# A change to a kernel

A Trainium2 kernel in Tile. Each change is traced through the code before it is run; then its result is given, and at the end why.

## The inputs

From the reference program:

~~~python
D_MODEL = 1024
BATCH = 1
SEQ = 512
DEPTH = 1
CHUNK = 64
Q_BLOCK = 128
N_MEM = 256
MIX_WIDTH = D_MODEL
FOX_WIDTH = MIX_WIDTH // 2
HGRN_WIDTH = MIX_WIDTH - FOX_WIDTH
FOX_HEAD_DIM = 64
FOX_HEADS = FOX_WIDTH // FOX_HEAD_DIM
HGRN_KEY_DIM = 128
HGRN_HEADS = HGRN_WIDTH // HGRN_KEY_DIM
HGRN_VAL_DIM = HGRN_WIDTH // HGRN_HEADS
X_HEADS = 4
X_HEAD_DIM = D_MODEL // X_HEADS
D_FF = 4 * D_MODEL
EPS = 1e-6
SPLITS = (FOX_WIDTH, FOX_WIDTH, FOX_WIDTH, FOX_HEADS, HGRN_WIDTH, HGRN_WIDTH, HGRN_WIDTH, HGRN_WIDTH)
IN_COLS = sum(SPLITS)
kernel_name = "hymba_fox_hgrn2_memory_block"
_drawn_inputs = setup_inputs
def setup_inputs(seed: int = 0) -> dict:
    key = jax.random.key(seed)
    ks = jax.random.split(key, 20)
    nrm = lambda k, shape, s: jax.random.normal(k, shape, jnp.float32) * s
    gain = lambda k, shape: 1.0 + 0.02 * jax.random.normal(k, shape, jnp.float32)
    return {
        "x": nrm(ks[0], (BATCH, SEQ, D_MODEL), 1.0),
        "mem": nrm(ks[1], (BATCH, N_MEM, D_MODEL), 1.0),
        "norm_mix_g": gain(ks[2], (DEPTH, D_MODEL)),
        "w_in": nrm(ks[3], (DEPTH, D_MODEL, IN_COLS), D_MODEL ** -0.5),
        "fox_f_bias": 1.0 + 0.1 * jax.random.normal(ks[4], (DEPTH, FOX_HEADS), jnp.float32),
        "hgrn_lb_logits": nrm(ks[5], (DEPTH + 1, HGRN_WIDTH), 0.1),
        "hgrn_norm_g": gain(ks[6], (DEPTH, HGRN_VAL_DIM)),
        "w_out": nrm(ks[7], (DEPTH, MIX_WIDTH, D_MODEL), MIX_WIDTH ** -0.5),
        "norm_x_g": gain(ks[8], (DEPTH, D_MODEL)),
        "norm_mem_g": gain(ks[9], (DEPTH, D_MODEL)),
        "w_xq": nrm(ks[10], (DEPTH, D_MODEL, D_MODEL), D_MODEL ** -0.5),
        "w_xkv": nrm(ks[11], (DEPTH, D_MODEL, 2 * D_MODEL), D_MODEL ** -0.5),
        "w_xo": nrm(ks[12], (DEPTH, D_MODEL, D_MODEL), D_MODEL ** -0.5),
        "norm_ff_g": gain(ks[13], (DEPTH, D_MODEL)),
        "w1": nrm(ks[14], (DEPTH, D_MODEL, D_FF), D_MODEL ** -0.5),
        "w2": nrm(ks[15], (DEPTH, D_FF, D_MODEL), D_FF ** -0.5),
        "final_norm_g": gain(ks[16], (D_MODEL,)),
    }
def setup_inputs(seed=0):
    import zlib
    import numpy as np
    out = dict(_drawn_inputs(seed))
    spreads = {}
    factors = {'norm_mix_g': 3.644,
     'fox_f_bias': 2.781,
     'hgrn_lb_logits': 8.0,
     'hgrn_norm_g': 6.769,
     'norm_x_g': 8.0,
     'norm_mem_g': 8.0,
     'norm_ff_g': 11.574,
     'final_norm_g': 8.212}
    for name, (base, spread) in spreads.items():
        noise = np.random.default_rng([zlib.crc32(name.encode()), seed]).standard_normal(out[name].shape)
        drawn = base * np.exp(spread * noise) if base else spread * noise
        out[name] = __import__('jax').numpy.asarray(drawn.astype(out[name].dtype))
    for name, factor in factors.items():
        out[name] = (out[name] * factor).astype(out[name].dtype)
    return out
~~~

## The kernel

This version passes the check below.

~~~python
from collections import deque
from contextlib import ExitStack
import concourse.bass as bass
import concourse.tile as tile
from concourse import mybir
from concourse._compat import with_exitstack
from concourse.masks import make_identity
F32 = mybir.dt.float32
R = mybir.dt.float32r
U8 = mybir.dt.uint8
AF = mybir.ActivationFunctionType
ALU = mybir.AluOpType
AX = mybir.AxisListType
P = 128
S = 512
NT = S // P
D = 1024
KC = D // P
M = 256
WT = 256
FH = 8
FD = 64
DFF = 4096
HG = 512
EPS = 1e-6
H1, H2, B0 = 1.6, 1.6, 3.0
GF = 5
WARM = 7
A1, A2 = 1.4, 1.2
X1, X2, X3, X4 = 1.5, 2.5, 1.5, 2.0
NEG = -3.0e38
@with_exitstack
def emit(
    ctx: ExitStack,
    tc: tile.TileContext,
    x: bass.AP,
    mem: bass.AP,
    norm_mix_g: bass.AP,
    w_in: bass.AP,
    fox_f_bias: bass.AP,
    hgrn_lb_logits: bass.AP,
    hgrn_norm_g: bass.AP,
    w_out: bass.AP,
    norm_x_g: bass.AP,
    norm_mem_g: bass.AP,
    w_xq: bass.AP,
    w_xkv: bass.AP,
    w_xo: bass.AP,
    norm_ff_g: bass.AP,
    w1: bass.AP,
    w2: bass.AP,
    final_norm_g: bass.AP,
    out: bass.AP,
):
    nc = tc.nc
    te, ve, ac, gp = nc.tensor, nc.vector, nc.scalar, nc.gpsimd
    x, mem, w_in, w_out = x[0], mem[0], w_in[0], w_out[0]
    w_xq, w_xkv, w_xo, w1, w2 = w_xq[0], w_xkv[0], w_xo[0], w1[0], w2[0]
    out = out[0]
    cp = ctx.enter_context(tc.tile_pool(name="cp", bufs=1))
    wrp = ctx.enter_context(tc.tile_pool(name="wrp", bufs=2))
    whp = ctx.enter_context(tc.tile_pool(name="whp", bufs=2))
    wlp = ctx.enter_context(tc.tile_pool(name="wlp", bufs=2))
    ap_ = ctx.enter_context(tc.tile_pool(name="ap", bufs=4))
    s4p = ctx.enter_context(tc.tile_pool(name="s4p", bufs=12))
    k4p = ctx.enter_context(tc.tile_pool(name="k4p", bufs=4))
    q2p = ctx.enter_context(tc.tile_pool(name="q2p", bufs=4))
    t3p = ctx.enter_context(tc.tile_pool(name="t3p", bufs=2))
    t2p = ctx.enter_context(tc.tile_pool(name="t2p", bufs=10))
    s3p = ctx.enter_context(tc.tile_pool(name="s3p", bufs=4))
    smp = ctx.enter_context(tc.tile_pool(name="smp", bufs=24))
    drp = ctx.enter_context(tc.tile_pool(name="drp", bufs=1, space=bass.MemoryType.DRAM))
    mmp = ctx.enter_context(tc.tile_pool(name="mmp", bufs=3, space=bass.MemoryType.PSUM))
    pvp = ctx.enter_context(tc.tile_pool(name="pvp", bufs=1, space=bass.MemoryType.PSUM))
    scp = ctx.enter_context(tc.tile_pool(name="scp", bufs=2, space=bass.MemoryType.PSUM))
    trp = ctx.enter_context(tc.tile_pool(name="trp", bufs=2, space=bass.MemoryType.PSUM))
    def act_tile(name):
        return ap_.tile([P, KC, S], R, tag="act", name=name)
    def s4(shape, name, dt=F32):
        return s4p.tile([P] + shape, dt, tag="s4", name=name)
    def k4(shape, name, dt=F32):
        return k4p.tile([P] + shape, dt, tag="k4", name=name)
    def q2(name):
        return q2p.tile([P, S], R, tag="q2", name=name)
    def t3(name):
        return t3p.tile([P, S], F32, tag="t3", name=name)
    def t2(name, dt=F32, shape=(S,)):
        return t2p.tile([P] + list(shape), dt, tag="t2", name=name)
    def sm(n, name):
        if n > 8:
            return s3p.tile([P, n], F32, tag="s3", name=name, padded_shape=[P, 32])
        return smp.tile([P, n], F32, tag="sm", name=name, padded_shape=[P, 8])
    def mm(name, shape=(S,)):
        return mmp.tile([P] + list(shape), F32, tag="mm", name=name)
    def pvt(name):
        return pvp.tile([P, S], F32, tag="pv", name=name)
    def sc(name, shape=(S,)):
        return scp.tile([P] + list(shape), F32, tag="sc", name=name)
    def tr(name, shape=(S,)):
        return trp.tile([P] + list(shape), F32, tag="tr", name=name)
    def f(a):
        return a.bitcast(F32)
    def panel(w, n0):
        return [(slice(0, WT), w[:, n0 : n0 + WT].rearrange("(k p) n -> p k n", p=P))]
    specs = []
    for n0 in (2056, 2312, 1544, 1800, 2568, 2824, 3080, 3336):
        specs.append(panel(w_in, n0))
    specs[4].append((slice(WT, WT + FH), w_in[:, 1536:1544].rearrange("(k p) n -> p k n", p=P)))
    for p in range(4):
        specs.append(
            [
                (slice(0, P), w_in[:, p * P : (p + 1) * P].rearrange("(k p) n -> p k n", p=P)),
                (slice(P, 2 * P), w_in[:, 512 + p * P : 512 + (p + 1) * P].rearrange("(k p) n -> p k n", p=P)),
            ]
        )
        if p % 2 == 0:
            specs.append(panel(w_in, 1024 + p // 2 * WT))
    for j in range(4):
        specs.append(panel(w_xkv, D + j * WT))
    for j in range(4):
        specs.append(panel(w_xkv, j * WT))
    for w in (w_out, w_xq, w_xo):
        for j in range(4):
            specs.append(panel(w, j * WT))
    NG = DFF // HG
    def up_panel(g, j):
        specs.append(panel(w1, g * HG + j * WT))
    def down_panels(g):
        for j in range(2):
            specs.append([(None, w2[g * HG : (g + 1) * HG, j * S : (j + 1) * S].rearrange("(k p) n -> p k n", p=P))])
    up_panel(0, 0)
    for g in range(NG):
        if g < NG - 1:
            up_panel(g, 1)
            up_panel(g + 1, 0)
        if g == NG - 2:
            up_panel(NG - 1, 1)
        down_panels(g)
    stream = []
    state = {"used": 0}
    def load_next(parts=2, between=None):
        i = len(stream)
        if i >= len(specs):
            return []
        spec = specs[i]
        wide = spec[0][0] is None
        nw = max(sl.stop for sl, _ in spec) if not wide else S
        shape = [P, 4, S] if wide else [P, KC, nw]
        pad = [P, 4, S + 2 * FH] if wide else [P, KC, WT + FH]
        hi = whp.tile(shape, R, tag="wh", name=f"wh{i}", padded_shape=pad)
        lo = wlp.tile(shape, R, tag="wl", name=f"wl{i}", padded_shape=pad)
        stream.append((hi, lo))
        nh, nk = shape[1] // 2, shape[1] // parts
        raws = []
        def part(q):
            ks = slice(q * nk, (q + 1) * nk)
            if q * nk % nh == 0:
                raws.append(wrp.tile([P, nh, shape[2]], F32, tag="wr", name=f"wr{i}{q}", padded_shape=[P, nh, pad[2]]))
            raw = raws[-1][:, q * nk % nh : q * nk % nh + nk, :]
            for sl, src in spec:
                nc.sync.dma_start(raw if wide else raw[:, :, sl], src[:, ks, :])
            if between is not None:
                between(q)
            def split():
                ac.activation(hi[:, ks, :], raw, AF.Copy)
                ve.tensor_tensor(lo[:, ks, :], raw, f(hi[:, ks, :]), ALU.subtract)
            return split
        return [part(q) for q in range(parts)]
    def next_panel():
        while len(stream) < min(state["used"] + 2, len(specs)):
            for split in load_next():
                split()
        r = stream[state["used"]]
        state["used"] += 1
        return r
    def chunk(t, k, sl):
        if isinstance(t, list):
            n = KC // len(t)
            return t[k // n][:, k % n, sl]
        return t[:, k, sl]
    def gemm_fm(ps, wt, col, ahi, alo, n=S, order=range(KC)):
        whi, wlo = wt
        sl = slice(col, col + P)
        for n_, k in enumerate(order):
            hi, lo = chunk(ahi, k, slice(0, n)), chunk(alo, k, slice(0, n))
            te.matmul(ps, whi[:, k, sl], hi, start=n_ == 0, stop=False)
            te.matmul(ps, whi[:, k, sl], lo, start=False, stop=False)
            te.matmul(ps, wlo[:, k, sl], hi, start=False, stop=n_ == KC - 1)
            yield 3 * n / 2400
    def gemm_tm(ps, wt, ahi, alo, tb, nk=KC):
        whi, wlo = wt
        sl = slice(tb * P, (tb + 1) * P)
        for k in range(nk):
            hi, lo = chunk(ahi, k, sl), chunk(alo, k, sl)
            te.matmul(ps, hi, whi[:, k, :], start=k == 0, stop=False)
            te.matmul(ps, hi, wlo[:, k, :], start=False, stop=False)
            te.matmul(ps, lo, whi[:, k, :], start=False, stop=k == nk - 1)
            yield 3 * whi.shape[2] / 2400
    class Fill:
        def __init__(self):
            self.q = deque()
            self.credit = 0.0
        def add(self, gen, name=None):
            self.q.append((gen, name))
        def step(self):
            gen, _ = self.q[0]
            try:
                return next(gen)
            except StopIteration:
                self.q.popleft()
                return 0.0
        def run(self, us):
            self.credit += us
            while self.credit > 0 and self.q:
                self.credit -= self.step()
            if not self.q:
                self.credit = 0.0
        def until(self, name):
            while any(n == name for _, n in self.q):
                self.credit -= self.step()
            self.credit = max(self.credit, 0.0)
    def zipped(a, b):
        for n, c in enumerate(a):
            yield c
            if n % 2 == 1:
                yield next(b, 0.0)
        yield from b
    def fill_rest(fl):
        while fl.q:
            yield fl.step()
    fill = Fill()
    def run_now(gen):
        for _ in gen:
            pass
    ctx.enter_context(tc.manual_schedule(engines={mybir.EngineType.PE}))
    ident = cp.tile([P, P], F32, name="ident")
    make_identity(nc, ident)
    xt = ap_.tile([P, NT, D], F32, tag="act", name="xt")
    gmr = t2("gmr", F32, (P,))[0:KC, :]
    ac.dma_start(gmr, norm_mix_g[0].rearrange("(k p) -> k p", p=P))
    def load_x(g):
        gs = slice(g * WT, (g + 1) * WT)
        nc.sync.dma_start(xt[:, :, gs], x[:, gs].rearrange("(t p) n -> p t n", p=P))
    load_x(0)
    first = load_next(4, lambda q: load_x(q + 1) if q < 3 else None)
    rows = t2("rows", F32, (P,))[0:33, :]
    for r, src in ((0, norm_x_g), (8, norm_mem_g), (16, norm_ff_g)):
        nc.sync.dma_start(rows[r : r + 8, :], src[0].rearrange("(k p) -> k p", p=P))
    nc.sync.dma_start(rows[24:25, :], hgrn_norm_g)
    nc.sync.dma_start(rows[25:33, :], hgrn_lb_logits.rearrange("r (k p) -> (r k) p", p=P))
    mhalf = cp.tile([P, 8], F32, name="mhalf")
    ve.memset(mhalf, -0.5)
    ones = cp.tile([P, 1], F32, name="ones")
    ve.memset(ones, 1.0)
    def rstd_of(ms, n, name, r=None):
        e = sm(n, name + "e")
        gp.tensor_scalar(e, ms, 1.0, EPS, op0=ALU.mult, op1=ALU.add)
        if r is None:
            r = sm(n, name)
        gp.tensor_tensor(r, e, mhalf[:, 0:n], op=ALU.pow)
        return r
    def norm_rows(t, name):
        ms = sm(2, name + "m")
        for i in range(2):
            junk = t2(f"{name}j{i}")
            ac.activation(junk, t[:, i * S : (i + 1) * S], AF.Square, scale=1.0 / 32.0, accum_out=ms[:, i : i + 1])
        ve.tensor_tensor(ms[:, 0:1], ms[:, 0:1], ms[:, 1:2], ALU.add)
        r = rstd_of(ms[:, 0:1], 1, name + "r")
        ve.tensor_scalar(t, t, r, None, op0=ALU.mult)
    def norm_T(src, g, hi, lo, n, name, also=None, cs=range(KC)):
        for c in cs:
            ps = tr(f"{name}t{c}", (n,))
            for tb in range(n // P):
                te.transpose(ps[:, tb * P : (tb + 1) * P], src(tb, c), ident)
            hc, lc = chunk(hi, c, slice(0, n)), chunk(lo, c, slice(0, n))
            ac.activation(hc, ps, AF.Identity, scale=g[:, c : c + 1])
            ve.scalar_tensor_tensor(lc, ps, g[:, c : c + 1], f(hc), op0=ALU.mult, op1=ALU.subtract)
            if also is not None:
                also(c, ps)
    mlev = (1, 2, 4, 8, 16, 32, 64)
    mku = cp.tile([P, 2, 7, 64], U8, name="mku")
    for half in range(2):
        mkf = t2(f"mkf{half}", F32, (7, 64))
        gp.memset(mkf, 1.0)
        for li, m in enumerate(mlev):
            v = mkf[:, li, :].rearrange("p (b m) -> p b m", m=m)
            nb = 64 // m
            o = half * m
            gp.affine_select(out=v, in_=v, compare_op=ALU.is_ge, fill=0.0, base=-o, pattern=[[-2 * m, nb], [0, m]], channel_multiplier=1)
            gp.affine_select(out=v, in_=v, compare_op=ALU.is_ge, fill=0.0, base=o + m - 1, pattern=[[2 * m, nb], [0, m]], channel_multiplier=-1)
        gp.tensor_copy(mku[:, half], mkf)
    tri = cp.tile([P, 2, P], F32, name="tri")
    gp.memset(tri, 1.0)
    gp.affine_select(out=tri[:, 0, :], in_=tri[:, 0, :], compare_op=ALU.is_ge, fill=0.0, base=0, pattern=[[1, P]], channel_multiplier=-1)
    hn_hi, hn_lo = act_tile("hn_hi"), act_tile("hn_lo")
    fb = cp.tile([P, FH], F32, name="fb")
    gp.dma_start(fb, fox_f_bias[0].partition_broadcast(P))
    xTd = drp.tile([4, P, 2, S], F32, name="xTd")
    park = {}
    ms0 = sm(NT, "ms0")
    xps = {}
    def x_T(c):
        xps[c] = (tr, sc, pvt)[(0, 0, 1, 1, 2, 0, 0, 1)[c]](f"xn{c}")
        for tb in range(NT):
            te.transpose(xps[c][:, tb * P : (tb + 1) * P], xt[:, tb, c * P : (c + 1) * P], ident)
    def x_hi(c):
        ac.activation(hn_hi[:, c, :], xps[c], AF.Identity, scale=g_mix[:, c : c + 1])
    def x_lo(c):
        ve.scalar_tensor_tensor(hn_lo[:, c, :], xps[c], g_mix[:, c : c + 1], f(hn_hi[:, c, :]), op0=ALU.mult, op1=ALU.subtract)
    def x_park(c):
        part, new_ = c // 2, c // 2 not in park
        if new_:
            park[part] = s4([2, S], f"xT{part}")
        dst = park[part][:, c % 2, :]
        if c % 2 == 0:
            ac.activation(dst, xps[c], AF.Copy)
        else:
            ve.tensor_copy(dst, xps[c])
        if not new_:
            gp.dma_start(xTd[part], park[part])
    def x_sq(tb):
        junk = s4([D], f"x0j{tb}")
        if tb < 2:
            ac.activation(junk, xt[:, tb, :], AF.Square, scale=1.0 / 32.0, accum_out=ms0[:, tb : tb + 1])
        else:
            ve.tensor_tensor_reduce(out=junk, in0=xt[:, tb, :], in1=xt[:, tb, :], scale=1.0 / D, scalar=0.0, op0=ALU.mult, op1=ALU.add, accum_out=ms0[:, tb : tb + 1])
    if WARM:
        zero = t2("zero", mybir.dt.bfloat16)
        ve.memset(zero, 0.0)
        wps = pvt("warm")
        for _ in range(WARM):
            te.matmul(wps, zero[:, 0:P], zero, start=True, stop=True)
    gmp = pvt("gmp")[:, 0:KC]
    te.transpose(gmp, gmr, ident[0:KC, 0:KC])
    g_mix = cp.tile([P, KC], F32, name="g_mix")
    with tc.manual_schedule(engines={mybir.EngineType.Activation, mybir.EngineType.DVE}):
        ve.tensor_copy(g_mix, gmp)
        x_T(0)
        x_T(1)
        first[0]()
        x_hi(0)
        x_lo(0)
        x_hi(1)
        x_lo(1)
        wt0 = stream[0]
        state["used"] = 1
        gfps = [mm(f"gf{i}") for i in range(2)]
        gfg = [gemm_fm(gfps[i], wt0, i * P, hn_hi, hn_lo) for i in range(2)]
        second = []
        jobs = (
            (first[1],),
            (lambda: x_park(0), lambda: x_park(1), first[2]),
            (first[3], lambda: second.extend(load_next())),
            (lambda: x_sq(0), lambda: x_park(3)),
            (lambda: x_sq(1),),
            (lambda: x_sq(2), lambda: second[0]()),
            (lambda: x_sq(3), lambda: second[1]()),
            (lambda: x_park(2),),
        )
        for c in range(KC):
            for g in gfg:
                next(g)
            if c + 2 < KC:
                x_T(c + 2)
                x_hi(c + 2)
                x_lo(c + 2)
            for job in jobs[c]:
                job()
        for g in gfg:
            assert next(g, None) is None
        gps = sc("gps", (33,))
        te.transpose(gps, rows, ident[0:33, 0:33])
        gv = cp.tile([P, 33], F32, name="gv")
        ve.tensor_copy(gv, gps)
        lmx = sm(4, "lmx")
        ve.tensor_tensor(lmx, gv[:, 25:29], gv[:, 29:33], ALU.max)
        le = cp.tile([P, 2, 4], F32, name="le")
        ve.tensor_tensor(le, gv[:, 25:33].rearrange("p (r k) -> p r k", r=2), lmx.unsqueeze(1).to_broadcast([P, 2, 4]), ALU.subtract)
        ac.activation(le, le, AF.Exp)
        lden = sm(4, "lden")
        lb = cp.tile([P, 4], F32, name="lb")
        oml = cp.tile([P, 4], F32, name="oml")
        wt1 = stream[1]
        state["used"] = 2
        third = load_next()
        gfps.append(mm("gf2"))
        gf2 = gemm_fm(gfps[2], wt1, 0, hn_hi, hn_lo)
        for _ in range(GF):
            next(gf2)
        ve.tensor_tensor(lden, le[:, 0, :], le[:, 1, :], ALU.add)
        ve.reciprocal(lden, lden)
        ve.tensor_tensor(lb, le[:, 0, :], lden, ALU.mult)
        ve.tensor_scalar(oml, lb, -1.0, 1.0, op0=ALU.mult, op1=ALU.add)
        x_park(4)
        x_park(5)
        x_park(6)
        x_park(7)
        third[0]()
        r0 = cp.tile([P, NT], F32, name="r0")
        rstd_of(ms0, NT, "r0", r0)
        pb = sc("rbc")
        for tb in range(NT):
            te.matmul(pb[:, tb * P : (tb + 1) * P], r0[:, tb : tb + 1].to_broadcast([P, P]), ident, start=True, stop=True)
        rbc = cp.tile([P, S], F32, name="rbc")
        ve.tensor_copy(rbc, pb)
        run_now(gf2)
        third[1]()
    g_x, g_mem, g_ff, g_h = gv[:, 0:8], gv[:, 8:16], gv[:, 16:24], gv[:, 24:25]
    Fg, Mv, Sa, Ag = [], [], [], []
    for hp in range(2):
        Fg.append(s4([2, S], f"F{hp}"))
        Mv.append(s4([2, S], f"mov{hp}"))
        Sa.append(s4([2, S], f"sta{hp}"))
    def kt_(h):
        return (Sa, Mv)[h % 2][h // 2][:, h % 2, :]
    def qt_(h):
        return (Mv, Sa)[h % 2][h // 2][:, h % 2, :]
    for hp in range(2):
        for j in range(2):
            h = 2 * hp + j
            if h == 3:
                gfps.append(mm("gf3"))
                run_now(gemm_fm(gfps[3], wt1, P, hn_hi, hn_lo))
            ps = gfps[h]
            sg = t2(f"sg{h}")
            ve.tensor_tensor(sg, ps, rbc, ALU.mult)
            ac.activation(sg, sg, AF.Sigmoid)
            ac.activation(Fg[hp][:, j, :], sg, AF.Identity, scale=oml[:, h : h + 1], bias=lb[:, h : h + 1])
            ac.activation(kt_(h), Fg[hp][:, j, :], AF.Identity, scale=-1.0, bias=1.0)
    for hp in range(2):
        wt = next_panel()
        for j in range(2):
            h = 2 * hp + j
            ps = mm(f"gq{h}")
            run_now(gemm_fm(ps, wt, j * P, hn_hi, hn_lo))
            ve.tensor_tensor(qt_(h), ps, rbc, ALU.mult)
            ac.activation(qt_(h), qt_(h), AF.Silu)
    def proj_tm(dst, n0, func, name):
        wt = next_panel()
        for tp in range(2):
            ps = mm(f"{name}{n0}{tp}", (2, WT))
            for j in range(2):
                yield from gemm_tm(ps[:, j, :], wt, hn_hi, hn_lo, 2 * tp + j)
            for j in range(2):
                tb = 2 * tp + j
                ac.activation(dst[tp][:, j, n0 : n0 + WT], ps[:, j, :], func, scale=r0[:, tb : tb + 1])
    iv = [s4([2, S], f"iv{t}") for t in range(2)]
    gg = []
    fvt = []
    z = sm(32, "z")
    z3 = z.rearrange("p (t h) -> p t h", h=FH)
    def proj_if():
        wt = next_panel()
        for tb in range(NT):
            ps = mm(f"gi0{tb}", (WT + FH,))
            yield from gemm_tm(ps, wt, hn_hi, hn_lo, tb)
            ac.activation(iv[tb // 2][:, tb % 2, 0:WT], ps[:, 0:WT], AF.Identity, scale=r0[:, tb : tb + 1])
            ve.scalar_tensor_tensor(z3[:, tb, :], ps[:, WT : WT + FH], r0[:, tb : tb + 1], fb, op0=ALU.mult, op1=ALU.add)
    def new(lst, name):
        lst.extend((k4 if name == "gg" else s4)([2, S], f"{name}{t}") for t in range(2))
        return
        yield
    fill.add(proj_if(), "ff")
    fill.add(proj_tm(iv, WT, AF.Identity, "gi"))
    fill.add(new(gg, "gg"))
    for n0 in (0, WT):
        fill.add(proj_tm(gg, n0, AF.Silu, "gg"), f"gg{n0}")
    for hp in range(2):
        A_ = s4([8, P], f"A{hp}")
        Ag.append(A_)
        for j in range(2):
            h = 2 * hp + j
            ps = sc(f"dg{h}", (4, P))
            for c in range(NT):
                cs = slice(c * P, (c + 1) * P)
                te.matmul(ps[:, c, :], kt_(h)[:, cs], qt_(h)[:, cs], start=True, stop=True)
            ve.tensor_tensor(A_[:, 4 * j : 4 * j + 4, :], ps, ident.unsqueeze(1).to_broadcast([P, 4, P]), ALU.mult)
            gp.tensor_tensor(qt_(h), qt_(h), Fg[hp][:, j, :], op=ALU.mult)
            fill.run(1.6)
    Ft = cp.tile([P, NT, FH], F32, name="Ft")
    Fd = drp.tile([FH, S], F32, name="Fd")
    pre, lf = sm(32, "pre"), sm(32, "lf")
    def gates():
        za = sm(32, "za")
        ac.activation(za, z, AF.Abs)
        ac.activation(za, za, AF.Exp, scale=-1.0)
        ac.activation(za, za, AF.Ln, bias=1.0)
        ve.scalar_tensor_tensor(lf, z, 0.0, za, op0=ALU.min, op1=ALU.subtract)
        ve.tensor_copy(pre[:, 0:8], lf[:, 0:8])
        for tb in range(1, NT - 1):
            b8 = slice(tb * FH, (tb + 1) * FH)
            ve.tensor_tensor(pre[:, b8], pre[:, (tb - 1) * FH : tb * FH], lf[:, b8], ALU.add)
    def gate_sums():
        pF = tr("pF", (32,))
        te.matmul(pF, tri[:, 0, :], lf, start=True, stop=False)
        te.matmul(pF[:, FH:32], tri[:, 1, :], pre[:, 0:24], start=False, stop=True)
        ve.tensor_copy(Ft, pF.rearrange("p (t h) -> p t h", h=FH))
    def gate_rows():
        pFr = tr("pFr")
        for tb in range(NT):
            te.transpose(pFr[0:FH, tb * P : (tb + 1) * P], Ft[:, tb, :], ident)
        Fr = t2("Fr")
        ve.tensor_copy(Fr[0:FH, :], pFr[0:FH, :])
        gp.dma_start(Fd, Fr[0:FH, :])
    def halves(a, m):
        return a.rearrange("p (b two m) -> p b two m", two=2, m=m)
    for li, m in enumerate(mlev):
        nb = 64 // m
        if li == 3:
            fill.until("ff")
            gates()
        if li == 5:
            gate_sums()
        if li == 6:
            gate_rows()
        for hp in range(2):
            F_, M_, S_, A_ = Fg[hp], Mv[hp], Sa[hp], Ag[hp]
            mix = t2(f"mix{hp}{m}", F32, (NT, P))
            mv_ = halves(mix.rearrange("p c t -> p (c t)"), m)
            ac.activation(mv_[:, :, 0, :], halves(kt_(2 * hp), m)[:, :, 0, :], AF.Copy)
            ac.activation(mv_[:, :, 1, :], halves(qt_(2 * hp + 1), m)[:, :, 1, :], AF.Copy)
            ps = sc(f"lv{hp}{m}", (NT, 2, 64))
            for c in range(NT):
                rhs = bass.AP(M_.tensor, M_.offset + c * P + m, [list(M_.ap[0]), [S - m, 2], [2 * m, nb], [1, m]])
                te.matmul(ps[:, c].rearrange("p u (b m) -> p u b m", m=m), mix[:, c, :], rhs, start=True, stop=True)
            for j in range(2):
                ve.copy_predicated(
                    A_[:, 4 * j : 4 * j + 4].rearrange("p c (b two m) -> p c b two m", two=2, m=m)[:, :, :, 1 - j, :],
                    mku[:, j, li, :].rearrange("p (b m) -> p b m", m=m).unsqueeze(1).to_broadcast([P, NT, nb, m]),
                    ps[:, :, j, :].rearrange("p c (b m) -> p c b m", m=m),
                )
            for j in range(2):
                h = 2 * hp + j
                qv, kv, fv = halves(qt_(h), m), halves(kt_(h), m), halves(F_[:, j, :], m)
                bshape = [P, S // (2 * m), m]
                ve.tensor_tensor(qv[:, :, 1, :], qv[:, :, 1, :], fv[:, :, 0, 0:1].to_broadcast(bshape), ALU.mult)
                (ve, gp)[j].tensor_tensor(kv[:, :, 0, :], kv[:, :, 0, :], fv[:, :, 1, 0:1].to_broadcast(bshape), op=ALU.mult)
            fv = halves(F_.rearrange("p h t -> p (h t)"), m)
            gp.tensor_tensor(fv[:, :, 0, 0:1], fv[:, :, 0, 0:1], fv[:, :, 1, 0:1], op=ALU.mult)
            fill.run(2.7)
    fq, fk, fF = {}, {}, {}
    def fox_proj(p):
        wt = next_panel()
        fq[p] = [q2(f"q{p}{j}") for j in range(2)]
        ps = mm(f"pq{p}")
        yield from gemm_fm(ps, wt, 0, hn_hi, hn_lo)
        t = t3(f"qs{p}")
        ve.scalar_tensor_tensor(t, ps, 0.125, rbc, op0=ALU.mult, op1=ALU.mult)
        for j in range(2):
            r, r2 = slice(64 * j, 64 * j + 64), slice(64 - 64 * j, 128 - 64 * j)
            ac.activation(fq[p][j][r, :], t[r, :], AF.Copy)
            ve.tensor_tensor(fq[p][j][r2, :], t[r, :], f(fq[p][j][r, :]), ALU.subtract)
        kh, kl = k4([2, S], f"kh{p}", R), k4([2, S], f"kl{p}", R)
        fk[p] = (kh, kl)
        for j in range(2):
            gp.memset(f(kl[64 - 64 * j : 128 - 64 * j, j, :]), 0.0)
        ps = mm(f"pk{p}")
        yield from gemm_fm(ps, wt, P, hn_hi, hn_lo)
        t = t3(f"ks{p}")
        ve.tensor_tensor(t, ps, rbc, ALU.mult)
        for j in range(2):
            r, r2 = slice(64 * j, 64 * j + 64), slice(64 - 64 * j, 128 - 64 * j)
            ac.activation(kh[r, j, :], t[r, :], AF.Copy)
            ac.activation(kh[r2, j, :], t[r, :], AF.Copy)
            ve.tensor_tensor(kl[r, j, :], t[r, :], f(kh[r, j, :]), ALU.subtract)
    fill.add(fox_proj(0), "proj0")
    fill.until("gg256")
    fill.run(1.0)
    for hp in range(2):
        pa = tr(f"pa{hp}", (NT, P))
        for c in range(NT):
            te.transpose(pa[:, c, :], Ag[hp][:, 4 + c, :], ident)
        ac.activation(Ag[hp][:, 4:8, :], pa, AF.Copy)
        fill.run(1.0)
    mt = []
    for t in range(2):
        m_ = s4([D], f"mt{t}")
        gp.dma_start(m_, mem[t * P : (t + 1) * P, :])
        norm_rows(m_, f"m{t}")
        mt.append(m_)
    mx_hi, mx_lo = act_tile("mx_hi"), act_tile("mx_lo")
    St = None
    pending = None
    def to_mix(c, rec):
        cs = slice(c * P, (c + 1) * P)
        pr = tr(f"pr{c}", (4, P))
        for h in range(4):
            te.transpose(pr[:, h, :], rec[:, h, :], ident)
        ac.activation(mx_hi[:, 4:8, cs], pr, AF.Identity, scale=g_h)
        ve.scalar_tensor_tensor(mx_lo[:, 4:8, cs], pr, g_h, f(mx_hi[:, 4:8, cs]), op0=ALU.mult, op1=ALU.subtract)
    for c in range(NT):
        cs = slice(c * P, (c + 1) * P)
        it = iv[c // 2][:, c % 2, :].rearrange("p (h v) -> p h v", v=P)
        gt = gg[c // 2][:, c % 2, :].rearrange("p (h v) -> p h v", v=P)
        if c < NT - 1:
            pk = tr(f"pk{c}", (4, P))
            for h in range(4):
                te.transpose(pk[:, h, :], kt_(h)[:, cs], ident)
            kt = t2(f"kt{c}", F32, (4, P))
            ac.activation(kt, pk, AF.Copy)
        po = sc(f"po{c}", (4, P))
        for h in range(4):
            te.matmul(po[:, h, :], Ag[h // 2][:, (h % 2) * 4 + c, :], it[:, h, :], start=True, stop=c == 0)
            if c > 0:
                te.matmul(po[:, h, :], qt_(h)[:, cs], St[:, h, :], start=False, stop=True)
        hs = sm(4, f"hs{c}")
        for h in range(4):
            j = t2(f"hj{c}{h}", F32, (P,))
            ac.activation(j, po[:, h, :], AF.Square, scale=128.0 ** -0.5, accum_out=hs[:, h : h + 1])
        hr = rstd_of(hs, 4, f"hr{c}")
        rec = t2(f"rec{c}", F32, (4, P))
        for h in range(4):
            ve.scalar_tensor_tensor(rec[:, h, :], po[:, h, :], hr[:, h : h + 1], gt[:, h, :], op0=ALU.mult, op1=ALU.mult)
        fill.run(H1)
        if c < NT - 1:
            pst = sc(f"pst{c}", (4, P))
            for h in range(4):
                te.matmul(pst[:, h, :], kt[:, h, :], it[:, h, :], start=True, stop=True)
            Sn = t2(f"S{c}", F32, (4, P))
            if c == 0:
                ve.tensor_copy(Sn, pst)
            else:
                for h in range(4):
                    ve.scalar_tensor_tensor(
                        Sn[:, h, :], St[:, h, :], Fg[h // 2][:, h % 2, c * P : c * P + 1], pst[:, h, :], op0=ALU.mult, op1=ALU.add
                    )
            St = Sn
        if pending is not None:
            to_mix(*pending)
        pending = (c, rec)
        fill.run(H2)
    me_hi, me_lo, xvh, xvl, kTh, kTl = [], [], [], [], [], []
    def mem_T():
        me_hi.extend(s4([4, M], f"meh{t}", R) for t in range(2))
        me_lo.extend(s4([4, M], f"mel{t}", R) for t in range(2))
        for c in range(KC):
            norm_T(lambda tb, c: mt[tb][:, c * P : (c + 1) * P], g_mem, me_hi, me_lo, M, "mn", cs=(c,))
            yield 0.25
    def mem_v(j):
        wt = next_panel()
        if j == 0:
            xvh.extend(s4([D], f"xvh{t}", R) for t in range(2))
            xvl.extend(s4([D], f"xvl{t}", R) for t in range(2))
        ps = mm(f"xv{j}", (2, WT))
        js = slice(j * WT, (j + 1) * WT)
        for t in range(2):
            yield from gemm_tm(ps[:, t, :], wt, me_hi, me_lo, t)
        for t in range(2):
            ac.activation(xvh[t][:, js], ps[:, t, :], AF.Copy)
            ve.tensor_tensor(xvl[t][:, js], ps[:, t, :], f(xvh[t][:, js]), ALU.subtract)
    def mem_k(j):
        wt = next_panel()
        kT = k4([2, 2, M], f"kT{j}", R)
        ps = mm(f"xk{j}", (2, M))
        for i in range(2):
            yield from gemm_fm(ps[:, i, :], wt, i * P, me_hi, me_lo, M)
        ac.activation(kT[:, 0], ps, AF.Copy)
        ve.tensor_tensor(kT[:, 1], ps, f(kT[:, 0]), ALU.subtract)
        kTh.append(kT[:, 0])
        kTl.append(kT[:, 1])
    units = [(p, tb, j) for p in range(4) for tb in range(NT) for j in range(2)]
    prob, probT, fpv = {}, {}, {}
    def fox_bias(u):
        p, tb, j = u
        h, n = 2 * p + j, (tb + 1) * P
        if tb == 0:
            fF[h] = t2(f"nF{h}")
            gp.dma_start(fF[h], Fd[h, :].partition_broadcast(P))
        bi = t2(f"bi{h}{tb}")
        prob[u] = bi
        ts_ = slice(tb * P, n)
        gp.tensor_scalar(bi[:, 0:n], fF[h][:, 0:n], -1.0, Ft[:, tb, h : h + 1], op0=ALU.mult, op1=ALU.add)
        gp.affine_select(out=bi[:, ts_], in_=bi[:, ts_], compare_op=ALU.is_ge, fill=NEG, base=0, pattern=[[-1, P]], channel_multiplier=1)
    def fox_scores(u):
        p, tb, j = u
        h, n = 2 * p + j, (tb + 1) * P
        ts_ = slice(tb * P, n)
        kh, kl = fk[p]
        ps = sc(f"ps{h}{tb}")
        te.matmul(ps[:, 0:n], fq[p][j][:, ts_], kh[:, j, 0:n], start=True, stop=False)
        te.matmul(ps[:, 0:n], fq[p][j][:, ts_], kl[:, j, 0:n], start=False, stop=True)
        b = prob[u][:, 0:n]
        mx = sm(1, f"mx{h}{tb}")
        ve.tensor_tensor_reduce(out=b, in0=ps[:, 0:n], in1=b, scale=-1.0, scalar=-NEG, op0=ALU.add, op1=ALU.min, accum_out=mx)
        den = sm(1, f"dn{h}{tb}")
        ac.activation(b, b, AF.Exp, bias=mx, scale=-1.0, accum_out=den)
        ve.reciprocal(den, den)
        ve.tensor_scalar(b, b, den, None, op0=ALU.mult)
    def fox_T(u):
        p, tb, j = u
        h, n = 2 * p + j, (tb + 1) * P
        pt = tr(f"pt{h}{tb}")
        for sb in range(tb + 1):
            ss = slice(sb * P, (sb + 1) * P)
            te.transpose(pt[:, ss], prob[u][:, ss], ident)
        probT[u] = t2(f"pts{h}{tb}")
        if j == 0:
            ac.activation(probT[u][:, 0:n], pt[:, 0:n], AF.Copy)
        else:
            ve.tensor_copy(probT[u][:, 0:n], pt[:, 0:n])
    def fox_out(p, tb):
        if tb == 0:
            fpv[p] = pvt(f"pv{p}")
        pv = fpv[p]
        ts_ = slice(tb * P, (tb + 1) * P)
        for sb in range(tb + 1):
            for j in range(2):
                h = 2 * p + j
                te.matmul(
                    pv[64 * j : 64 * j + 64, ts_],
                    fvt[sb // 2][:, sb % 2, h * FD : (h + 1) * FD],
                    probT[p, tb, j][:, sb * P : (sb + 1) * P],
                    start=sb == 0,
                    stop=sb == tb,
                )
        if tb == NT - 1:
            ac.activation(mx_hi[:, p, :], pv, AF.Copy)
            ve.tensor_tensor(mx_lo[:, p, :], pv, f(mx_hi[:, p, :]), ALU.subtract)
    fill.until("proj0")
    fvt.extend(s4([2, S], f"fv{t}") for t in range(2))
    fill.add(proj_tm(fvt, 0, AF.Identity, "fv"), "fv0")
    fox_bias(units[0])
    fill.run(2.0)
    to_mix(*pending)
    fill.run(B0)
    for n in range(len(units) + 2):
        if n < len(units):
            p, tb, j = units[n]
            if (tb, j) == (0, 0):
                fill.until(f"proj{p}")
                if p == 0:
                    fill.add(zipped(fox_proj(1), mem_T()), "proj1")
                elif p == 1:
                    fill.add(fox_proj(2), "proj2")
                    fill.add(proj_tm(fvt, WT, AF.Identity, "fv"), "fv256")
                elif p == 2:
                    fill.until("fv256")
                    fill.add(fox_proj(3), "proj3")
                    for i in range(4):
                        fill.add(mem_v(i))
                    for i in range(4):
                        fill.add(mem_k(i))
            if n == 2:
                fill.until("fv0")
            if n + 1 < len(units):
                fox_bias(units[n + 1])
            fox_scores(units[n])
        fill.run(A1)
        if n >= 2 and units[n - 2][2] == 1:
            fox_out(*units[n - 2][0:2])
        fill.run(A2)
        if 1 <= n <= len(units):
            fox_T(units[n - 1])
    hT = []
    def load_hT():
        for j in range(4):
            t = s4([2, S], f"hT{j}")
            gp.dma_start(t, xTd[j])
            hT.append(t)
    def hTc(c):
        return hT[c // 2][:, c % 2, :]
    run_now(fill_rest(fill))
    load_hT()
    def residual(src_hi, src_lo, g, dst_hi, dst_lo, name, ssq, order, nlast, after=None):
        ps_, gens = {}, {}
        def open_(c):
            if c % 2 == 0:
                open_.wt = next_panel()
            ps_[c] = mm(f"{name}{c}")
            gens[c] = gemm_fm(ps_[c], open_.wt, (c % 2) * P, src_hi, src_lo, order=order)
        def early():
            for c in range(3):
                open_(c)
                for _ in range(KC - nlast):
                    yield next(gens[c])
        def rest():
            for c in range(KC):
                if c not in gens:
                    open_(c)
                yield from gens[c]
                hc = hTc(c)
                ve.tensor_tensor(hc, hc, ps_[c], ALU.add)
                ac.activation(dst_hi[:, c, :], hc, AF.Identity, scale=g[:, c : c + 1])
                ve.scalar_tensor_tensor(dst_lo[:, c, :], hc, g[:, c : c + 1], f(dst_hi[:, c, :]), op0=ALU.mult, op1=ALU.subtract)
                if c == 0:
                    gp.tensor_tensor(ssq, hc, hc, op=ALU.mult)
                else:
                    sq = t2(f"{name}sq{c}")
                    gp.tensor_tensor(sq, hc, hc, op=ALU.mult)
                    gp.tensor_tensor(ssq, ssq, sq, op=ALU.add)
                if after is not None and c > 0:
                    after(c - 1)
        return early, rest
    def mean_sq(ssq, name):
        pm = tr(name, (NT,))
        for tb in range(NT):
            te.matmul(pm[:, tb : tb + 1], ssq[:, tb * P : (tb + 1) * P], ones, start=True, stop=True)
        ms = sm(NT, name + "m")
        ve.tensor_scalar(ms, pm, 1.0 / D, None, op0=ALU.mult)
        return ms
    x1_hi, x1_lo = act_tile("x1_hi"), act_tile("x1_lo")
    ssq1 = t2("ssq1")
    _, wo_rest = residual(mx_hi, mx_lo, g_x, x1_hi, x1_lo, "wo", ssq1, (4, 5, 6, 7, 0, 1, 2, 3), 1)
    run_now(wo_rest())
    o_hi, o_lo = act_tile("o_hi"), act_tile("o_lo")
    x2 = []
    xq, xps, xpr, xpT = {}, {}, {}, {}
    def x_proj(h):
        wt = next_panel()
        xq[h] = []
        for i in range(2):
            ps = mm(f"xq{h}{i}")
            yield from gemm_fm(ps, wt, i * P, x1_hi, x1_lo)
            a, b = q2(f"xqh{h}{i}"), q2(f"xql{h}{i}")
            ac.activation(a, ps, AF.Copy)
            ve.tensor_tensor(b, ps, f(a), ALU.subtract)
            xq[h].append((a, b))
    run_now(x_proj(0))
    ms1 = mean_sq(ssq1, "pm1")
    r1 = rstd_of(ms1, NT, "r1")
    r16 = cp.tile([P, NT], F32, name="r16")
    gp.tensor_scalar(r16, r1, 1.0 / 16.0, 0.0, op0=ALU.mult, op1=ALU.add)
    def x_scores(h, tp):
        ps = sc(f"xs{h}{tp}", (2, M))
        for j in range(2):
            ts_ = slice((2 * tp + j) * P, (2 * tp + j + 1) * P)
            for i in range(2):
                a, b = xq[h][i]
                kh_, kl_ = kTh[h][:, i, :], kTl[h][:, i, :]
                te.matmul(ps[:, j, :], a[:, ts_], kh_, start=i == 0, stop=False)
                te.matmul(ps[:, j, :], a[:, ts_], kl_, start=False, stop=False)
                te.matmul(ps[:, j, :], b[:, ts_], kh_, start=False, stop=i == 1)
        mx = sm(2, f"xm{h}{tp}")
        ve.tensor_reduce(mx, ps, AX.X, ALU.max)
        nm = sm(2, f"xn{h}{tp}")
        ve.scalar_tensor_tensor(nm, mx, -1.0, r16[:, 2 * tp : 2 * tp + 2], op0=ALU.mult, op1=ALU.mult)
        den = sm(2, f"xd{h}{tp}")
        pr_ = t2(f"xp{h}{tp}", F32, (2, M))
        for j in range(2):
            tb = 2 * tp + j
            ac.activation(pr_[:, j, :], ps[:, j, :], AF.Exp, bias=nm[:, j : j + 1], scale=r16[:, tb : tb + 1], accum_out=den[:, j : j + 1])
        ve.reciprocal(den, den)
        for j in range(2):
            ve.tensor_scalar(pr_[:, j, :], pr_[:, j, :], den[:, j : j + 1], None, op0=ALU.mult)
        xpr[h, tp] = pr_
    def x_T_(h, tp):
        if tp == 0:
            xpT[h] = [tr(f"xpt{h}{mc}") for mc in range(2)]
        for j in range(2):
            tb = 2 * tp + j
            for mc in range(2):
                te.transpose(xpT[h][mc][:, tb * P : (tb + 1) * P], xpr[h, tp][:, j, mc * P : (mc + 1) * P], ident)
    def x_out(h, pth, ptl):
        for vb in range(2):
            c = 2 * h + vb
            vs = slice(c * P, (c + 1) * P)
            ps = pvt(f"xo{c}") if vb == 0 else sc(f"xo{c}")
            for mc in range(2):
                te.matmul(ps, xvh[mc][:, vs], pth[:, mc, :], start=mc == 0, stop=False)
                te.matmul(ps, xvh[mc][:, vs], ptl[:, mc, :], start=False, stop=False)
                te.matmul(ps, xvl[mc][:, vs], pth[:, mc, :], start=False, stop=mc == 1)
            ac.activation(o_hi[:, c, :], ps, AF.Copy)
            ve.tensor_tensor(o_lo[:, c, :], ps, f(o_hi[:, c, :]), ALU.subtract)
    acc = []
    def to_tok(c):
        ps = tr(f"ht{c}")
        for tb in range(NT):
            te.transpose(ps[:, tb * P : (tb + 1) * P], hTc(c)[:, tb * P : (tb + 1) * P], ident)
        for tb in range(NT):
            d, s_ = acc[tb][:, c * P : (c + 1) * P], ps[:, tb * P : (tb + 1) * P]
            if tb % 2 == 0:
                ac.activation(d, s_, AF.Copy)
            else:
                ve.tensor_copy(d, s_)
    fill.add(x_proj(1), "xq1")
    fill.run(2.0)
    for h in range(4):
        if 0 < h < 3:
            fill.add(x_proj(h + 1), f"xq{h + 1}")
        elif h == 3:
            x2_hi, x2_lo = act_tile("x2_hi"), act_tile("x2_lo")
            ssq2 = t2("ssq2")
            early, rest = residual(o_hi, o_lo, g_ff, x2_hi, x2_lo, "xw", ssq2, range(KC), 2, to_tok)
            fill.add(early())
        x_scores(h, 0)
        fill.run(X1)
        x_scores(h, 1)
        fill.run(X2)
        x_T_(h, 0)
        fill.run(X3)
        x_T_(h, 1)
        pth, ptl = s4([2, S], f"pth{h}", R), s4([2, S], f"ptl{h}", R)
        for mc in range(2):
            ac.activation(pth[:, mc, :], xpT[h][mc], AF.Copy)
            ve.tensor_tensor(ptl[:, mc, :], xpT[h][mc], f(pth[:, mc, :]), ALU.subtract)
        if h < 3:
            fill.until(f"xq{h + 1}")
        else:
            fill.run(X4)
        x_out(h, pth, ptl)
    run_now(fill_rest(fill))
    acc.extend(s4([D], f"acc{tb}") for tb in range(NT))
    run_now(rest())
    gfin = k4([D], "gfin")
    gp.dma_start(gfin, final_norm_g.partition_broadcast(P))
    hid = {}
    def mlp_up(g, jp):
        wt = next_panel()
        for i in range(2):
            ps = mm(f"u{g}{jp}{i}")
            run_now(gemm_fm(ps, wt, i * P, x2_hi, x2_lo))
            if (g, jp, i) == (0, 0, 0):
                to_tok(KC - 1)
            u = t2(f"ur{g}{jp}{i}")
            ac.activation(u, ps, AF.Relu)
            sq = t2(f"us{g}{jp}{i}")
            ve.tensor_tensor(sq, u, u, ALU.mult)
            hb = s4([2, S], f"hb{g}{jp}{i}", R)
            ac.activation(hb[:, 0, :], sq, AF.Copy)
            ve.tensor_tensor(hb[:, 1, :], sq, f(hb[:, 0, :]), ALU.subtract)
            hid[g, 2 * jp + i] = hb
    def mlp_down(g, wt, half, tb):
        whi, wlo = wt
        ts_ = slice(tb * P, (tb + 1) * P)
        ps = mm(f"y{g}{half}{tb}")
        for k in range(4):
            hb = hid[g, k]
            te.matmul(ps, hb[:, 0, ts_], whi[:, k, :], start=k == 0, stop=False)
            te.matmul(ps, hb[:, 0, ts_], wlo[:, k, :], start=False, stop=False)
            te.matmul(ps, hb[:, 1, ts_], whi[:, k, :], start=False, stop=k == 3)
        a = acc[tb][:, half * S : (half + 1) * S]
        ve.scalar_tensor_tensor(a, ps, rs2[:, tb : tb + 1], a, op0=ALU.mult, op1=ALU.add)
    def final_norm(tb):
        o = k4([2, S], f"fo{tb}")
        a = acc[tb].rearrange("p (h n) -> p h n", h=2)
        ms = sm(2, f"fm{tb}")
        for half in range(2):
            ac.activation(o[:, half, :], a[:, half, :], AF.Square, scale=1.0 / 32.0, accum_out=ms[:, half : half + 1])
        e = sm(1, f"fe{tb}")
        gp.tensor_tensor(e, ms[:, 0:1], ms[:, 1:2], op=ALU.add)
        r = rstd_of(e, 1, f"fr{tb}")
        for half in range(2):
            hs_ = slice(half * S, (half + 1) * S)
            ve.scalar_tensor_tensor(o[:, half, :], a[:, half, :], r, gfin[:, hs_], op0=ALU.mult, op1=ALU.mult)
            (nc.sync, ac)[half].dma_start(out[tb * P : (tb + 1) * P, hs_], o[:, half, :])
    mlp_up(0, 0)
    ms2 = mean_sq(ssq2, "pm2")
    rs2 = cp.tile([P, NT], F32, name="rs2")
    ve.tensor_scalar(rs2, ms2, EPS, None, op0=ALU.add)
    ve.reciprocal(rs2, rs2)
    for g in range(NG):
        if g < NG - 1:
            mlp_up(g, 1)
            mlp_up(g + 1, 0)
        if g == NG - 2:
            mlp_up(NG - 1, 1)
        if g < NG - 1:
            for half in range(2):
                wt = next_panel()
                for tb in range(NT):
                    mlp_down(g, wt, half, tb)
        else:
            wts = [next_panel(), next_panel()]
            for tb in range(NT):
                for half in range(2):
                    mlp_down(g, wts[half], half, tb)
                final_norm(tb)
_INS = ['x', 'mem', 'norm_mix_g', 'w_in', 'fox_f_bias', 'hgrn_lb_logits', 'hgrn_norm_g', 'w_out', 'norm_x_g', 'norm_mem_g', 'w_xq', 'w_xkv', 'w_xo', 'norm_ff_g', 'w1', 'w2', 'final_norm_g']
_OUTS = [((1, 512, 1024), 'float32')]
def kernel(**inputs):
    import numpy as _np
    import concourse.bacc as _bacc
    import concourse.tile as _tile
    from concourse import mybir as _mybir
    from concourse.bass_utils import run_bass_kernel_spmd as _run
    nc = _bacc.Bacc("TRN2", target_bir_lowering=False, num_devices=1)
    arrays, args = {}, []
    for name in _INS:
        a = _np.ascontiguousarray(inputs[name])
        arrays[f"in_{name}_dram"] = a
        args.append(nc.dram_tensor(f"in_{name}_dram", a.shape, _mybir.dt.from_np(a.dtype), kind="ExternalInput").ap())
    for i, (shape, dtype) in enumerate(_OUTS):
        dt = _mybir.dt.from_np(_np.dtype(dtype))
        args.append(nc.dram_tensor(f"out_{i}_dram", shape, dt, kind="ExternalOutput").ap())
    with _tile.TileContext(nc) as tc:
        emit(tc, *args)
    r = _run(nc, [arrays], core_ids=[0])
    got = tuple(r.results[0][f"out_{i}_dram"] for i in range(len(_OUTS)))
    return got[0]
~~~

## The check

Each version is built for the chip and then run in the instruction-level simulator with its race detector on. The run must end, and the outputs must be finite and agree with the reference within bounds. A version can fail by a data race, a semaphore race, a deadlock, NaN or inf, wrong values, a read of memory that it has not written, or a refusal by the build. The simulator fills memory that was never written with NaN and refuses most reads of bytes that still belong to an earlier tile. Tile gives a tile its slot at its first write; tiles of one tag take their slots in the order in which the code first writes them, while other ready work may be reordered; a deadlock over slots is found when the kernel is built.

## Change 1, to the kernel above

~~~diff
--- before.py
+++ after.py
@@ -298,6 +298,10 @@
     xTd = drp.tile([4, P, 2, S], F32, name="xTd")
     park = {}
     ms0 = sm(NT, "ms0")
+    gv = cp.tile([P, 33], F32, name="gv")
+    lmx, lden = sm(4, "lmx"), sm(4, "lden")
+    le = cp.tile([P, 2, 4], F32, name="le")
+    lb, oml = cp.tile([P, 4], F32, name="lb"), cp.tile([P, 4], F32, name="oml")
     xps = {}
     def x_T(c):
         xps[c] = (tr, sc, pvt)[(0, 0, 1, 1, 2, 0, 0, 1)[c]](f"xn{c}")
@@ -347,39 +351,42 @@
         gfps = [mm(f"gf{i}") for i in range(2)]
         gfg = [gemm_fm(gfps[i], wt0, i * P, hn_hi, hn_lo) for i in range(2)]
         second = []
+        def l_soft():
+            gps = sc("gps", (33,))
+            te.transpose(gps, rows, ident[0:33, 0:33])
+            ve.tensor_copy(gv, gps)
+            ve.tensor_tensor(lmx, gv[:, 25:29], gv[:, 29:33], ALU.max)
+            ve.tensor_tensor(le, gv[:, 25:33].rearrange("p (r k) -> p r k", r=2), lmx.unsqueeze(1).to_broadcast([P, 2, 4]), ALU.subtract)
+            ac.activation(le, le, AF.Exp)
+            ve.tensor_tensor(lden, le[:, 0, :], le[:, 1, :], ALU.add)
+            ve.reciprocal(lden, lden)
+            ve.tensor_tensor(lb, le[:, 0, :], lden, ALU.mult)
+            ve.tensor_scalar(oml, lb, -1.0, 1.0, op0=ALU.mult, op1=ALU.add)
         jobs = (
             (first[1],),
             (lambda: x_park(0), lambda: x_park(1), first[2]),
             (first[3], lambda: second.extend(load_next())),
-            (lambda: x_sq(0), lambda: x_park(3)),
-            (lambda: x_sq(1),),
-            (lambda: x_sq(2), lambda: second[0]()),
+            (lambda: x_sq(0), lambda: x_park(3), lambda: x_park(2)),
+            (lambda: x_sq(1), lambda: x_sq(2)),
+            (lambda: second[0](),),
             (lambda: x_sq(3), lambda: second[1]()),
-            (lambda: x_park(2),),
+            (lambda: l_soft(),),
         )
         for c in range(KC):
             for g in gfg:
                 next(g)
             if c + 2 < KC:
                 x_T(c + 2)
+            for job in jobs[c][0:1] if c == 4 else ():
+                job()
+            if c + 2 < KC:
                 x_hi(c + 2)
                 x_lo(c + 2)
-            for job in jobs[c]:
+            for job in jobs[c][1:] if c == 4 else jobs[c]:
                 job()
         for g in gfg:
             assert next(g, None) is None
-        gps = sc("gps", (33,))
-        te.transpose(gps, rows, ident[0:33, 0:33])
-        gv = cp.tile([P, 33], F32, name="gv")
-        ve.tensor_copy(gv, gps)
-        lmx = sm(4, "lmx")
-        ve.tensor_tensor(lmx, gv[:, 25:29], gv[:, 29:33], ALU.max)
-        le = cp.tile([P, 2, 4], F32, name="le")
-        ve.tensor_tensor(le, gv[:, 25:33].rearrange("p (r k) -> p r k", r=2), lmx.unsqueeze(1).to_broadcast([P, 2, 4]), ALU.subtract)
-        ac.activation(le, le, AF.Exp)
-        lden = sm(4, "lden")
-        lb = cp.tile([P, 4], F32, name="lb")
-        oml = cp.tile([P, 4], F32, name="oml")
+        x_park(7)
         wt1 = stream[1]
         state["used"] = 2
         third = load_next()
@@ -387,15 +394,6 @@
         gf2 = gemm_fm(gfps[2], wt1, 0, hn_hi, hn_lo)
         for _ in range(GF):
             next(gf2)
-        ve.tensor_tensor(lden, le[:, 0, :], le[:, 1, :], ALU.add)
-        ve.reciprocal(lden, lden)
-        ve.tensor_tensor(lb, le[:, 0, :], lden, ALU.mult)
-        ve.tensor_scalar(oml, lb, -1.0, 1.0, op0=ALU.mult, op1=ALU.add)
-        x_park(4)
-        x_park(5)
-        x_park(6)
-        x_park(7)
-        third[0]()
         r0 = cp.tile([P, NT], F32, name="r0")
         rstd_of(ms0, NT, "r0", r0)
         pb = sc("rbc")
@@ -404,29 +402,39 @@
         rbc = cp.tile([P, S], F32, name="rbc")
         ve.tensor_copy(rbc, pb)
         run_now(gf2)
+        gfps.append(mm("gf3"))
+        gf3 = gemm_fm(gfps[3], wt1, P, hn_hi, hn_lo)
+        Fg, Mv, Sa, Ag = [], [], [], []
+        for hp in range(2):
+            Fg.append(s4([2, S], f"F{hp}"))
+            Mv.append(s4([2, S], f"mov{hp}"))
+            Sa.append(s4([2, S], f"sta{hp}"))
+        def kt_(h):
+            return (Sa, Mv)[h % 2][h // 2][:, h % 2, :]
+        def qt_(h):
+            return (Mv, Sa)[h % 2][h // 2][:, h % 2, :]
+        sg = [t2(f"sg{h}") for h in range(4)]
+        def gate(h):
+            ve.tensor_tensor(sg[h], gfps[h], rbc, ALU.mult)
+            ac.activation(sg[h], sg[h], AF.Sigmoid)
+        def forget(h):
+            F_ = Fg[h // 2][:, h % 2, :]
+            ac.activation(F_, sg[h], AF.Identity, scale=oml[:, h : h + 1], bias=lb[:, h : h + 1])
+            ac.activation(kt_(h), F_, AF.Identity, scale=-1.0, bias=1.0)
+        x_park(4)
+        x_park(6)
+        gate(0)
+        gate(1)
+        x_park(5)
+        third[0]()
         third[1]()
+        run_now(gf3)
+        gate(2)
+        for h in range(3):
+            forget(h)
     g_x, g_mem, g_ff, g_h = gv[:, 0:8], gv[:, 8:16], gv[:, 16:24], gv[:, 24:25]
-    Fg, Mv, Sa, Ag = [], [], [], []
-    for hp in range(2):
-        Fg.append(s4([2, S], f"F{hp}"))
-        Mv.append(s4([2, S], f"mov{hp}"))
-        Sa.append(s4([2, S], f"sta{hp}"))
-    def kt_(h):
-        return (Sa, Mv)[h % 2][h // 2][:, h % 2, :]
-    def qt_(h):
-        return (Mv, Sa)[h % 2][h // 2][:, h % 2, :]
-    for hp in range(2):
-        for j in range(2):
-            h = 2 * hp + j
-            if h == 3:
-                gfps.append(mm("gf3"))
-                run_now(gemm_fm(gfps[3], wt1, P, hn_hi, hn_lo))
-            ps = gfps[h]
-            sg = t2(f"sg{h}")
-            ve.tensor_tensor(sg, ps, rbc, ALU.mult)
-            ac.activation(sg, sg, AF.Sigmoid)
-            ac.activation(Fg[hp][:, j, :], sg, AF.Identity, scale=oml[:, h : h + 1], bias=lb[:, h : h + 1])
-            ac.activation(kt_(h), Fg[hp][:, j, :], AF.Identity, scale=-1.0, bias=1.0)
+    gate(3)
+    forget(3)
     for hp in range(2):
         wt = next_panel()
         for j in range(2):
~~~

### Trace

1. Hunks in order.
   - Hunk 1: the handles `gv`, `lmx`, `lden`, `le`, `lb`, `oml` are created beside `ms0` (pool `cp`, tag `sm`).
   - Hunk 2a: `l_soft()` gathers the transpose of `rows` (tag `sc`), the lower-bound softmax and the results `lb`, `oml`. It becomes the job of c=7.
   - Hunk 2b: `x_park(2)` moves from c=7 to c=3, `x_sq(2)` from c=5 to c=4, and `x_sq(1)` goes before `x_hi(6)`. `x_park(7)` follows the loop.
   - Hunk 3: the late softmax ops, `x_park(4..7)` and `third[0]()` leave their old place.
   - Hunk 4: `gf3`, the tiles `Fg`/`Mv`/`Sa`, four `sg` tiles, `gate` and `forget` enter the manually ordered block. Only `gate(3)` and `forget(3)` stay outside it.

2. Handles. `lb, oml = cp.tile(..., name="lb"), cp.tile(..., name="oml")` sits in a `bufs=1` pool without a tag. Could both land on one slot? A shared slot would deadlock, since both stay live. Each call passes its own name, as every other `cp` tile does. How the builder forms a default tag for a tuple assignment is not printed. The names are distinct, so no clash shows, but a residual doubt stays. `lmx` and `lden` carry the explicit tag `sm` with 24 slots, and slots are given at first write, so early creation costs nothing.

3. Job table. `jobs` still has 8 entries, and `(lambda: second[0](),)` is a one-element tuple. At c=4 `jobs[4][0:1]` is `x_sq(1)` and `jobs[4][1:]` is `x_sq(2)`; other trips run `()` first and then the full entry. Every `x_sq` runs once: 0 at c=3, 1 and 2 at c=4, 3 at c=6. `rstd_of(ms0, ...)` therefore reads four written columns.

4. Weights in the loop. Quarter q covers k=2q and 2q+1. `first[0]` precedes the loop, `first[1]` runs at c=0 for k=2, `first[2]` at c=1 for k=4, and `first[3]` at c=2 for k=6. `second` is filled at c=2, used at c=5 and c=6, and `wt1` is first read after the loop. All of it is in place.

5. PSUM slots during the loop. Tags by c: 0,1 `tr`; 2,3 `sc`; 4 `pv`; 5,6 `tr`; 7 `sc`.
   - c=2: `x_T(4)` takes the single `pv` slot once `g_mix` has been copied from `gmp`; that copy is first in the block.
   - c=3: `x_T(5)` needs a `tr` slot. `x_park(0)` and `x_park(1)` ran at c=1, after both hi/lo reads.
   - c=4: `x_T(6)` takes the other `tr` slot.
   - c=5: `x_T(7)` needs `sc`; `xps[2]` and `xps[3]` were both parked at c=3. Previously only one was free here.
   - c=7: `gps` takes the remaining `sc` slot beside `xps[7]`. No reader of the earlier tiles is queued behind it.

6. Parking order. `x_park(3)` comes first, so it creates `park[1]`; `x_park(2)` finds it, writes column 0 and issues the DMA to `xTd[1]`. After the loop, 7 creates `park[3]`, 4 creates `park[2]`, 6 completes part 3 and 5 completes part 2. Each part gets both halves before `gp.dma_start(xTd[part], park[part])`, and all four parts are stored before `load_hT`.

7. `l_soft`. `rows` gets 8+8+8+1+8 = 33 rows from sync DMAs emitted much earlier, so the `[0:33]` transpose reads only written rows. The gfps groups issue their `stop` in the same trip before this job, and they lie in other banks anyway. The vector queue waits on `Exp`; the scalar queue ahead of `Exp` holds `x_sq` and `second[1]`, none of which depends on a later vector op. No cycle forms. Operand memories are legal: `gv` is read from SBUF, and `gps` alone is the PSUM input.

8. `pb = sc("rbc")`. Does a slot exist? `gps` is freed by the copy into `gv`, and `x_park(7)` frees `xps[7]`. Both lines precede it in the vector order, and neither waits on `pb`.

9. The moved gf3. `mm` has three slots, all held by gf0, gf1 and gf2. `mm("gf3")` is created early, but its first write is `run_now(gf3)`. That write waits for a reader to release a slot. `gate(0)` reads gf0 on the vector engine, needing `rbc`, whose PE matmuls precede gf2's tail. PE order is pb, rest of gf2, gf3. Vector order is rbc, gate 0, gate 1, `x_park(5)`, the two third splits, gate 2. Gate 0 depends on nothing after gf3, and gate 2 reads gf2, finished earlier. The chain runs forward only.

10. Third panel between the gates. Its splits write `wh2`/`wl2`, which need panel 0's slots; gfg has ended all 16 generator steps by then. Its raw DMAs need the raw slots of `second`, whose splits ran at c=5 and c=6. The splits do not need gf3, and gf3 reads only `wt1`. `next_panel` later reuses panel 1's slots, after gf3 was emitted.

11. SBUF slots. `t2` has 10: `gmr`, `zero`, the masks and `rows` all have readers already issued, so four `sg` tiles fit. `s4` has 12: six F/mov/sta tiles plus the last two park tiles make 8, and the park tiles go with their DMAs. The `x_sq` junk tiles have no readers. First writes by `forget` come in the order F0, sta0, mov0, F1, sta1, mov1, each with a free slot.

12. Values. `kt_(0)`=Sa[0] column 0, `kt_(1)`=Mv[0] column 1, `kt_(2)`=Sa[1] column 0, `kt_(3)`=Mv[1] column 1, as before. `forget` reads `oml` and `lb`, written in `l_soft` before it. `gate(2)` precedes `forget(2)`, and `gate(3)` precedes `forget(3)` outside the block. The Trainium skill's PSUM page allows a vector op one PSUM tensor input; `gate` has one, with `rbc` in SBUF. The arithmetic is unchanged.

13. Remaining PSUM holds. `xps[4]`, `xps[5]` and `xps[6]` live until the later parks. The next `tr` and `pv` users (`pF`, `pFr`, `pv0`) come far afterwards.

14. Weighing. No order cycle, unwritten read or illegal operand was found. The riskiest access is gf3's first write into gf0's bank, closed by `gate(0)` standing before `run_now(gf3)` without depending on it. The small remaining doubt is the tuple-assigned `lb`/`oml` pair. The forecast is that the version passes.

Verdict before the run: it passes the check (chance of passing: 90 in 100).

### Result

The version passed the check.

## Why change 1 passed

A near version deadlocked:

~~~text
DeadlockException: Deadlock detected!
Tile gps_341 (needed by I-342, InstMatmult from kernel.py::356) is waiting for a slot of tag 'sc' of pool 'scp' (bufs=2); all of that tag's slots are held by xn2_227, xn7_316.
Tile wr30_461 (needed by I-462, InstDMACopy from kernel.py::161) is waiting for a slot of tag 'wr' of pool 'wrp' (bufs=2); all of that tag's slots are held by wr20_357, wr21_359.
If the tiles on a line above must be live at the same time, raise bufs= for their tag or give some of them another tag.
  line 994, in kernel: with _tile.TileContext(nc) as tc:
~~~

From that version to this one:

~~~diff
--- before.py
+++ after.py
@@ -367,5 +367,5 @@
             (lambda: x_park(0), lambda: x_park(1), first[2]),
             (first[3], lambda: second.extend(load_next())),
-            (lambda: x_sq(0), lambda: x_park(3)),
+            (lambda: x_sq(0), lambda: x_park(3), lambda: x_park(2)),
             (lambda: x_sq(1), lambda: x_sq(2)),
             (lambda: second[0](),),
@@ -387,5 +387,4 @@
         for g in gfg:
             assert next(g, None) is None
-        x_park(2)
         x_park(7)
         wt1 = stream[1]
~~~

The tightest place is tag `sc` with 2 slots. Its tiles are first written in the order xn2, xn3, xn7, gps, rbc. `x_T(7)` at c=5 needs one slot and `gps` at c=7 needs the other, so with `x_park(7)` after the loop both `x_park(2)` and `x_park(3)` must be queued before `l_soft()`. The line that does it is `(lambda: x_sq(0), lambda: x_park(3), lambda: x_park(2))` at c=3.

In the near version `x_park(2)` stood after the loop. xn7 took xn3's slot and xn2 kept the other, exactly the holders the message lists for `gps_341`. `x_park(2)` is `ac.activation(dst, xps[c], AF.Copy)`. In the manual Activation order it stood behind `ac.activation(le, le, AF.Exp)`, which depends through `gv` on the transpose into `gps`. xn7's last reader, `x_park(7)`, is a vector copy behind `ve.tensor_copy(gv, gps)`. Neither holder could be released. The `wr30` line is likely a consequence: wr20 and wr21 await the third panel's splits, queued behind the blockage.

The rule comes from the code's manual order and the message: at least one slot of the tag must come free through a last reader that is not queued behind work that needs the new tile. In the passing version xn7's reader `x_park(7)` is queued so, and xn2's and xn3's are not. Before the change, `gps` was transposed after the job `x_park(2)` of c=7.

On a chip. No chip run of this version is shown, and a pass in the simulator leaves that open.

The trace in hindsight. Step 5 decided it: xn2 and xn3 "were both parked at c=3", which leaves `gps` a slot beside xn7. That step's close is false: "No reader of the earlier tiles is queued behind it." `x_park(7)`, `x_park(4)`, `x_park(5)` and `x_park(6)`, four readers, are all queued behind `l_soft()`; this is harmless because xn2 and xn3 are already released. Step 14 put the greatest risk at gf3's write into gf0's bank, while the near version broke at `sc`; gf3 is sound through `gate(0)`. Step 2's doubt about a default tag for the tuple-assigned `lb` and `oml` rested on a guess about the builder; the pass settles it.

To carry over. When a PSUM allocation moves earlier inside a manually ordered block, list the current holders of its tag and check that enough of their last readers stand, on their own engine's queue, before any instruction that depends on the new tile.
